# A change to a kernel

A Trainium2 kernel in raw Bass. Each change is traced through the code before it is run; then its result is given, and at the end why.

## The inputs

From the reference program:

~~~python
D_MODEL = 1024
BATCH = 1
SEQ = 512
DEPTH = 2
GRID_W = 64
CTX_LEN = 256
POOL_W = 256
POOL_WINDOWS = (2, 4, 8, 16)
POOL_GROUP = POOL_W // len(POOL_WINDOWS)
CONV_W = 256
CONV_K = 31
DIFF_W = 256
DIFF_HEADS = 4
DIFF_DH = DIFF_W // (2 * DIFF_HEADS)
NA_W = 256
NA_HEADS = 4
NA_DH = NA_W // NA_HEADS
NA_ROWS = 8
NA_COLS = 16
D_MIX = POOL_W + CONV_W + DIFF_W + NA_W
D_FF = 2816
N_MOD = 9
ROPE_BASE = 10000.0
EPS = 1e-6
LN_EPS = 1e-5
Q_BLOCK = 128
NEG_INF = -1e30
OFF_POOL = 0
OFF_CONV = OFF_POOL + POOL_W
OFF_DIFF = OFF_CONV + 2 * CONV_W
OFF_NA = OFF_DIFF + 3 * DIFF_W
D_IN = OFF_NA + 3 * NA_W
kernel_name = "hybrid_parallel_mixer_dit_block"
_drawn_inputs = setup_inputs
def setup_inputs(seed: int = 0) -> dict:
    key = jax.random.key(seed)
    ks = jax.random.split(key, 23)
    nrm = lambda k, shape, s: jax.random.normal(k, shape, jnp.float32) * s
    L, D = DEPTH, D_MODEL
    return {
        'x': nrm(ks[0], (BATCH, SEQ, D), 1.0),
        'c': nrm(ks[1], (BATCH, D), 1.0),
        'ctx': nrm(ks[2], (BATCH, CTX_LEN, D), 1.0),
        'c_ctx': nrm(ks[3], (D,), 1.0),
        'w_mod': nrm(ks[4], (L, D, N_MOD * D), 0.5 * D ** -0.5),
        'b_mod': nrm(ks[5], (L, N_MOD * D), 0.02),
        'g_norm': 1.0 + nrm(ks[6], (L, 3, D), 0.1),
        'ffn_in': nrm(ks[7], (L, 2, D, 2 * D_FF), D ** -0.5),
        'ffn_out': nrm(ks[8], (L, 2, D_FF, D), D_FF ** -0.5),
        'w_in': nrm(ks[9], (L, D, D_IN), D ** -0.5),
        'w_out': nrm(ks[10], (L, D_MIX, D), D_MIX ** -0.5),
        'pool_w': nrm(ks[11], (L, len(POOL_WINDOWS), POOL_GROUP, POOL_GROUP), POOL_GROUP ** -0.5),
        'pool_scale': 1.0 + nrm(ks[12], (L, POOL_W), 0.1),
        'conv_dw': nrm(ks[13], (L, CONV_K, CONV_W), CONV_K ** -0.5),
        'conv_dw_b': nrm(ks[14], (L, CONV_W), 0.02),
        'conv_ln_g': 1.0 + nrm(ks[15], (L, CONV_W), 0.1),
        'conv_ln_b': nrm(ks[16], (L, CONV_W), 0.02),
        'conv_pw': nrm(ks[17], (L, CONV_W, CONV_W), CONV_W ** -0.5),
        'conv_pw_b': nrm(ks[18], (L, CONV_W), 0.02),
        'diff_lambda': nrm(ks[19], (L, 4, DIFF_DH), 0.1),
        'diff_subln_g': 1.0 + nrm(ks[20], (L, 2 * DIFF_DH), 0.1),
        'na_rpb': nrm(ks[21], (L, NA_HEADS, 2 * NA_ROWS - 1, 2 * NA_COLS - 1), 0.1),
        'g_final': 1.0 + nrm(ks[22], (D,), 0.1),
    }
def setup_inputs(seed=0):
    import zlib
    import numpy as np
    out = dict(_drawn_inputs(seed))
    spreads = {}
    factors = {'pool_scale': 2.944,
     'conv_dw_b': 8.0,
     'conv_ln_g': 3.703,
     'conv_ln_b': 23.158,
     'conv_pw_b': 8.0,
     'diff_lambda': 5.851,
     'diff_subln_g': 3.66,
     'na_rpb': 45.157}
    for name, (base, spread) in spreads.items():
        noise = np.random.default_rng([zlib.crc32(name.encode()), seed]).standard_normal(out[name].shape)
        drawn = base * np.exp(spread * noise) if base else spread * noise
        out[name] = jnp.asarray(drawn.astype(out[name].dtype))
    for name, factor in factors.items():
        out[name] = (out[name] * factor).astype(out[name].dtype)
    return out
~~~

## The kernel

This version passes the check below. Parts that the changes do not touch are left out, as marked.

~~~python
import math
import numpy as np
import concourse.bass as bass
from concourse import mybir
F32 = mybir.dt.float32
F32R = mybir.dt.float32r
ALU = mybir.AluOpType
ACT = mybir.ActivationFunctionType
AX_X = mybir.AxisListType.X
P = 128
D = 1024
LAYERS = 2
LAT = 512
CTX = 256
TOK = LAT + CTX
# ... lines 16 to 36 left out
LAG = (4, 5)
# ... lines 38 to 57 left out
class Phase:
    def __init__(self, name, layer, half, group, pairs, kc, tokens, first):
        self.name, self.layer, self.half, self.group = name, layer, half, group
        self.pairs, self.kc, self.tokens, self.first = pairs, kc, tokens, first
        self.next_kc = 0
        self.after_norm = name == "mix_in" or name == "up" and group == 0
def plan_phases():
    out, unit = [], 0
    def add(name, layer, half, group, pairs, kc, tokens):
        nonlocal unit
        p = Phase(name, layer, half, group, pairs, kc, tokens, unit)
# ... lines 69 to 72 left out
    for layer in range(LAYERS):
        last = layer == LAYERS - 1
        for half in range(2):
            tokens = LAT if last and half == 1 else TOK
            for group in range(2):
                add("up", layer, half, group, FG, DC, tokens)
                add("down", layer, half, group, DC // 2, FG, tokens)
# ... lines 80 to 92 left out
def segments(p, mods):
    end = mods + p.after_norm
    out = [(0, 1, mods > 0 and not p.after_norm)]
    if end >= p.pairs - 1:
        out.append((1, p.pairs - 1, True))
    elif end > 1:
        out += [(1, end, True), (end, p.pairs - 1, False)]
    else:
        out.append((1, p.pairs - 1, False))
    return out + [(p.pairs - 1, p.pairs, end >= p.pairs)]
def attention_steps(with_ctx):
    out = []
    for pair in range(HEADS // 2):
        for t, c in [((0, 1), False), ((2, 3), False)] + [((0, 1), True)] * with_ctx:
            out += [("na", 2 * pair + odd, t, c, odd and t[0] == (0 if with_ctx else 2) and c == with_ctx) for odd in range(2)]
    for h in range(HEADS):
        tiles = [(t, False) for t in range(LAT // P)] + [(t, True) for t in range(CTX // P)] * with_ctx
        out += [("diff", h, (t,), c, n == len(tiles) - 1) for n, (t, c) in enumerate(tiles)]
    return out
def turned_at(steps, k):
    if 2 <= k < len(steps) + 2 and steps[k - 2][0] == "na":
        return k - 2
    if 3 <= k < len(steps) + 3 and steps[k - 3][0] == "diff":
# ... lines 116 to 126 left out
def value_jobs(with_ctx):
    jobs, at = [], 0
    for pair in range(HEADS // 2):
        for part in range(na_steps(with_ctx)):
            at += 2
            first = at + 2
            if not jobs:
                jobs.append(("na", pair, part, first + 1, 1))
            else:
                jobs.append(("na", pair, part, first, 1 if part == 2 else 2))
    for h in range(HEADS):
        at += LAT // P + with_ctx * (CTX // P)
        jobs.append(("diff", h, 0, at + 3, 3 + with_ctx if h < HEADS - 1 else 1))
    return jobs
def jobs_by(with_ctx, k):
    return sum(first + n <= k for *_, first, n in value_jobs(with_ctx))
def jobs_before(layer):
    return sum(len(value_jobs(n < LAYERS - 1)) for n in range(layer))
# ... lines 145 to 149 left out
SEMAPHORES = [
# ... lines 151 to 161 left out
    "scores", "neg_max", "exp", "stat", "sums_inverted", "probs", "half_scaled", "first_scaled", "na_hi", "na_lo", "turned", "probs_t", "pv", "head_out",
# ... lines 163 to 166 left out
        self.engine, self.sems, self.n = engine, sems, {}
    def wait(self, name, more=1):
# ... lines 169 to 175 left out
def trunk(nc, xT, cond, w_mod, b_mod, gains, g_final, w_up, w_down, w_in, w_out, pool_w, conv_pw,
          conv_vec, conv_taps, lam_in, subln, rpb, consts, rope, pool_inv, masks, out):
    sems = {name: nc.alloc_semaphore(name) for name in SEMAPHORES}
    cursor = [((nc.sbuf_base + 31) // 32) * 32]
    def place(name, shape, dtype=F32, at=None):
# ... lines 181 to 211 left out
    ones_r = place("ones_r", [P, P], F32R)
    ones = ones_r[:, :].bitcast(F32)
# ... lines 214 to 287 left out
    ps = nc.alloc_psum_tensor("ps", [P, 8 * 512], F32)
    slot = [ps[:, 0:1024], ps[:, 1024:2048]]
    turn = ps[:, 2048:3072]
    outs = ps[:, 3072:4096]
    roots = [turn[:, 0:LAT // 4], turn[:, LAT // 4:LAT // 2]]
    first_roots = [roots[0], outs[:, 1024 - LAT // 8:1024]]
    spread = [turn[:, LAT:2 * LAT], turn[:, LAT // 2:LAT]]
    mod_ps = outs[:, 0:2 * MOD_COLS // QUAD]
    mod_turn = outs[:, 2 * MOD_COLS:4 * MOD_COLS].rearrange("p (t c) -> p t c", t=2)
    first_ps = outs[:, 0:2 * MOD_COLS]
    first_out = [outs[:, 512 + 8 * j:520 + 8 * j].rearrange("p (w c t) -> p w c t", w=2, t=2) for j in range(MOD_FIRST // 2)]
    slot_free = ["slot_free0", "slot_free1"]
    raw_loaded = ["raw_loaded0", "raw_loaded1"]
    def probs_of(steps, k, s):
        j = k - sum(step[0] == "na" for step in steps)
# ... lines 303 to 311 left out
    def of_unit(s, tokens, flat):
        if flat or tokens < TOK:
            return slot[s][:, 0:tokens]
        return slot[s].rearrange("p (b c) -> p b c", b=2)[:, :, 0:EVEN]
# ... lines 316 to 339 left out
    def scores_before(layer):
        return sum(2 * len(attention_steps(n < LAYERS - 1)) for n in range(layer))
    def diff_scores(layer):
        return 2 * sum(s[0] == "diff" for s in attention_steps(layer < LAYERS - 1))
    def na_scores(layer):
        return 2 * HEADS * na_steps(layer < LAYERS - 1)
    def turned_before(layer):
        return sum(sum(len(s[2]) for s in attention_steps(n < LAYERS - 1)) for n in range(layer))
    with nc.Block() as block:
        @block.sync
        def _(sp):
            def load(dst, src, name="inputs"):
                sp.dma_start(dst, src).then_inc(sems[name], 16)
            def source(p, i, s):
                if p.name == "up":
                    return w_up[p.layer, p.half, p.group * FG + i, s]
                if p.name == "down":
                    return w_down[p.layer, p.half, p.group, 2 * i + s]
# ... lines 358 to 417 left out
            for half, (a, b, _) in enumerate(halves(LAT)):
# ... lines 419 to 423 left out
        def _(pool):
# ... lines 425 to 447 left out
            def mixer(layer, mods_before):
# ... lines 449 to 461 left out
                def step(instruction):
# ... lines 463 to 466 left out
                for c, inv in enumerate((act_buf, hid_buf)):
                    pool.wait_ge(sems[slot_free[c]], unit_pairs(layer, "mix_in") + POOL_U // 2 + 1)
                    u = z[:, POOL_U + c, :]
                    step(pool.memset(pool_a[:, :], 0.0))
                    step(pool.memset(pool_b[:, :], 0.0))
                    for a, b, at in parts:
                        step(pool.tensor_copy(pool_a[:, at:at + b - a], u[:, a:b]))
                    n = parts[-1][2] + parts[-1][1] - parts[-1][0] + PPAD
                    step(pool.tensor_tensor(pool_b[:, 1:n], pool_a[:, 0:n - 1], pool_a[:, 1:n], ALU.add))
                    if c == 0:
                        step(pool.tensor_tensor(pool_a[DH:P, 1:n - 1], pool_b[DH:P, 0:n - 2], pool_b[DH:P, 2:n], ALU.add))
                        halves = (pool_b, pool_a)
                    else:
                        step(pool.tensor_tensor(pool_a[:, 1:n - 1], pool_b[:, 0:n - 2], pool_b[:, 2:n], ALU.add))
                        step(pool.tensor_tensor(pool_b[:, 2:n - 2], pool_a[:, 0:n - 4], pool_a[:, 4:n], ALU.add))
                        step(pool.tensor_tensor(pool_a[DH:P, 4:n - 4], pool_b[DH:P, 0:n - 8], pool_b[DH:P, 8:n], ALU.add))
                        halves = (pool_b, pool_a)
                    for g, buf in enumerate(halves):
                        rows = slice(DH * g, DH * g + DH)
                        for a, b, at in parts:
                            step(pool.tensor_tensor(inv[rows, a:b], buf[rows, at:at + b - a], inv[rows, a:b], ALU.mult))
# ... lines 488 to 496 left out
                def mask_band(h):
                    m = mask[:, 1:2, :].to_broadcast([P, RPB_R - 1, GRID_W])
# ... lines 499 to 512 left out
                for k, (kind, h, tiles, ctx, last) in enumerate(steps):
# ... lines 514 to 529 left out
                    factor = nrsum[:, e - 1:e] if kind == "diff" else rsum[:, e:e + 1]
                    factor = factor.to_broadcast([P, keys.stop - keys.start])
                    probs = probs_of(steps, k, 1)
                    pool.tensor_tensor(probs[:, keys], probs[:, keys], factor, ALU.mult).then_inc(sems["half_scaled"], 1)
                    if kind == "diff":
# ... lines 535 to 541 left out
            for n_phase, (p, (b0, n)) in enumerate(zip(PHASES, MOD_PLAN)):
# ... lines 543 to 550 left out
                if p.name == "mix_out" or p.name == "down" and p.group == 1:
# ... lines 552 to 555 left out
        def _(act):
# ... lines 557 to 561 left out
                act.wait_ge(sems["unit_done"], 2 * i + (p.first + s + 1))
# ... lines 563 to 568 left out
            def root(tokens, half, sums=roots):
                a, b, _ = halves(tokens)[half]
# ... lines 571 to 603 left out
            def first_y():
                (a0, b0, _), (a1, b1, _) = halves(TOK)
# ... lines 606 to 637 left out
            def up(p, mods):
# ... lines 639 to 645 left out
                    act.wait_ge(sems["unit_done"], 2 * i + (p.first + 1))
# ... lines 647 to 650 left out
                    act.wait_ge(sems["slot_free1"], i + (pair0 + 1))
                    act.activation(h_hi[:, i, 0:n], hid_buf[:, 0:n], ACT.Copy).then_inc(sems["hidden_hi"], 1)
                act.wait_ge(sems["y_lo"], y_made[0])
                for a, b, _ in segments(p, mods):
# ... lines 655 to 660 left out
            def down(p, mods, squares):
# ... lines 662 to 671 left out
                for a, b, _ in segments(p, mods):
# ... lines 673 to 679 left out
            def down_last(p, norm):
                i, s0 = p.pairs - 1, ssq_made[0]
                (a0, b0, _), (a1, b1, _) = halves(p.tokens)
# ... lines 683 to 711 left out
                act.wait_ge(sems["unit_done"], 2 * i + (p.first + s + 1))
# ... lines 713 to 717 left out
            def mix_in(p):
# ... lines 719 to 725 left out
                def conv_root():
                    t.wait("conv_var")
                    act.activation(conv_quad[:, 0:n // 4], outs[:, 0:n // 4], ACT.Sqrt, bias=eps_t[:, 1:2], scale=1.0 / W).then_inc(sems["conv_sqrt"], 1)
# ... lines 729 to 760 left out
            def mixer(layer):
# ... lines 762 to 771 left out
                def pool_scale():
                    for c in range(WC):
                        t.wait("pool_mm")
                        act.activation(z[:, POOL_U + c, 0:n], (turn, outs)[c][:, 0:n], ACT.Identity,
                                       scale=cvecs[:, layer, 4, c:c + 1]).then_inc(sems["pool_out"], 1)
                def conv_bias(c):
                    t.wait("conv_pw")
                    act.activation(z[:, CONV_A + 2 * c, 0:n], outs[:, 0:n], ACT.Identity,
# ... lines 780 to 785 left out
                jobs = value_jobs(with_ctx)
                norm_at = None
                copied_at, done = {}, {}
                for n_job, (kind, h, part, first, n_iter) in enumerate(jobs):
                    c = 6 + h if kind == "na" else 4 + h // 2
                    copied_at = {at: chunk for at, chunk in copied_at.items() if chunk != c}
                    copied_at[first + n_iter - 1] = c
                    done[c] = n_job + 1
                def copy_out(c):
                    act.wait_ge(sems["pv"], jobs_before(layer) + done[c])
                    act.activation(mixed[c][:, 0:n], outs[:, 0:n], ACT.Copy).then_inc(sems["head_out"], 1)
                def exponentials(k, s):
                    kind, h, tiles, ctx, _ = steps[k]
                    keys = slice(LAT, TOK) if ctx else slice(0, TOK)
                    t.wait("neg_max")
                    free = k - 4 if k >= 4 and steps[k - 4][0] == "diff" else k - 2
                    if free >= 0 and (kind == "na" or steps[free][0] == "na" or free == k - 4):
# ... lines 803 to 805 left out
                    act.activation(probs_of(steps, k, s)[:, keys], slot[s][:, keys], ACT.Exp, bias=nmax[:, e:e + 1],
                                   accum_out=esum[:, e:e + 1]).then_inc(sems["exp"], 1)
                def copy_probs(k, q):
                    kind, h, tiles, ctx, last = steps[turned_at(steps, k)]
# ... lines 810 to 819 left out
                for k in range(len(steps) + 4):
# ... lines 821 to 861 left out
                    if copy_chunk is not None and copy_chunk != MIX_ORDER[-1]:
                        copy_out(copy_chunk)
                        if copy_chunk < 6:
                            t.wait("head_out")
                            act.activation(act_buf[:, 0:n], mixed[copy_chunk][:, 0:n], ACT.Square).then_inc(sems["head_sq"], 1)
                            norm_at = k + 1
                        else:
                            t.skip("head_out")
# ... lines 870 to 873 left out
                for n_made, m in enumerate(MIX_ORDER):
                    if n_made == DC // 2:
                        copy_out(MIX_ORDER[-1])
                        t.wait("head_out")
# ... lines 878 to 885 left out
            for p, (b0, mods) in zip(PHASES, MOD_PLAN):
                if p.name == "up":
                    up(p, mods)
                elif p.name == "down":
                    down(p, mods, squares=p.group == 1)
                    if p.group == 1:
# ... lines 892 to 899 left out
        def _(dve):
# ... lines 901 to 929 left out
            def mod_finish(b):
                dve.wait_ge(sems["mod_sum"], b - (MOD_FIRST - 1))
                dve.tensor_tensor(mod_diag[:, :, :], mod_ps.rearrange("p (n a) -> p n a", a=P // QUAD),
                                  quad_of[:, :].rearrange("p (n a) -> p n a", n=1).to_broadcast([P, 4, P // QUAD]),
# ... lines 934 to 937 left out
                dve.tensor_tensor(mod_vec[:, :, bass.ds(2 * b, 2)], mod_out[:, :].rearrange("p (t c) -> p t c", t=2),
                                  mod_bias[:, :, bass.ds(2 * b, 2)].to_broadcast([P, 2, 2]),
# ... lines 940 to 946 left out
            def invert_root(tokens, half):
                a, b, _ = halves(tokens)[half]
# ... lines 949 to 1001 left out
                    dve.wait_ge(sems["unit_done"], 2 * i + (p.first + 2))
# ... lines 1003 to 1009 left out
                                      ALU.mult).then_inc(sems["slot_free1"], 1)
# ... lines 1011 to 1022 left out
            def down(p, b0, mods, squares, gate):
# ... lines 1024 to 1027 left out
                if p.group == 0:
# ... lines 1029 to 1031 left out
                def body(i, ahead, with_mod, first):
                    if with_mod:
                        mod_block(b0 + i)
                    for s in range(2):
                        dve.wait_ge(sems["unit_done"], 2 * i + (p.first + s + 1))
                        for k, lo, hi, at in ((0, 0, EVEN, 0), (0, EVEN, LAT, LAT), (1, LAT, TOK, 2 * LAT - EVEN)) if n == TOK else ((0, 0, LAT, 0),):
                            ins = dve.scalar_tensor_tensor(x[:, 2 * i + s, lo:hi], slot[s][:, at:at + hi - lo],
# ... lines 1039 to 1057 left out
            def final_half(half):
                a, b, _ = halves(LAT)[half]
# ... lines 1060 to 1063 left out
            def down_last(p, b0, mods, norm):
# ... lines 1065 to 1070 left out
                def update(s, half):
# ... lines 1072 to 1074 left out
                    return dve.scalar_tensor_tensor(x[:, m, lo:hi], slot[s][:, at:at + hi - lo], gates[:, k, m:m + 1], x[:, m, lo:hi],
                                                    ALU.mult, ALU.add)
                def add_square(half):
                    lo, hi, _ = parts[half]
# ... lines 1079 to 1082 left out
                    dve.wait_ge(sems["unit_done"], 2 * i + p.first + s + 1)
# ... lines 1084 to 1122 left out
            def mix_in(p):
# ... lines 1124 to 1129 left out
                def convolve(n):
                    for _ in range(n):
# ... lines 1132 to 1153 left out
                def conv_center():
                    t.wait("conv_mean")
                    for c in range(WC):
                        for (a, b), at in zip(spans(n), (CONV_LAT, CONV_CTX)):
                            ins = dve.scalar_tensor_tensor(sq[c][:, a:b], outs[:, a:b], -1.0 / W, conv_acc[c][:, at], ALU.mult, ALU.add)
# ... lines 1159 to 1162 left out
                def conv_normalize():
                    t.wait("conv_spread")
                    for c in range(WC):
                        dve.tensor_tensor(sq[c][:, 0:n], sq[c][:, 0:n], outs[:, 0:n], ALU.mult).then_inc(sems["conv_norm"], 1)
                def copied(u):
                    dve.wait_ge(sems[slot_free[u % 2]], p.first // 2 + u // 2 + 1)
                for u in range(Z_UNITS):
# ... lines 1170 to 1181 left out
                    if u == CONV_G + 1:
                        copied(CONV_G)
                        copied(CONV_G + 1)
                        for c in range(WC):
                            for kind, (a, b) in kinds(TOK if with_ctx else LAT):
                                at = a + HALO * (kind + 1)
# ... lines 1188 to 1219 left out
            def mixer(p):
# ... lines 1221 to 1236 left out
                def maxima(k, s):
                    kind, h, tiles, ctx, _ = steps[k]
# ... lines 1239 to 1241 left out
                    dve.tensor_reduce(nmax[:, e:e + 1], slot[s][:, keys], AX_X, ALU.max,
                                      negate=True).then_inc(sems["neg_max"], 1)
                def invert_sums(k):
# ... lines 1245 to 1248 left out
                    if steps[k][0] == "diff":
# ... lines 1250 to 1257 left out
                def scale_probs(k):
                    kind, h, tiles, ctx, _ = steps[k]
# ... lines 1260 to 1263 left out
                    ins.then_inc(sems["first_scaled" if kind == "diff" else "probs"], 1)
# ... lines 1265 to 1270 left out
                def copy_second(k):
                    m = turned_at(steps, k)
                    if m is None or steps[m][0] != "na":
                        return
                    kind, h, tiles, ctx, last = steps[m]
# ... lines 1276 to 1285 left out
                for k in range(len(steps) + 4):
# ... lines 1287 to 1309 left out
                    if 2 <= k < len(steps) + 2:
                        kind, h, tiles, ctx, last = steps[k - 2]
                        if last and kind == "diff" and h == 1:
# ... lines 1313 to 1334 left out
                    ins = dve.scalar_tensor_tensor(scale1[:, tok, part], mod_vec[:, tok, DC + 2 * j:DC + 2 * j + 2], 1.0,
                                                   gain[:, 0, part], ALU.add, ALU.mult)
                ins.then_inc(sems["first_scale"], 1)
            def first_y():
                (a0, b0, _), (a1, b1, _) = halves(TOK)
                def low_parts(m):
                    t.wait("y_hi")
                    dve.scalar_tensor_tensor(y_lo[:, m, a0:b0], normed[m % 4][:, a0:b0], mod_vec[:, 0, m:m + 1],
                                             y_hi[:, m, a0:b0].bitcast(F32), ALU.add, ALU.subtract).then_inc(sems["y_lo"], 1)
                    t.wait("first_hi")
                    dve.scalar_tensor_tensor(y_lo[:, m, a1:b1], normed[m % 4][:, a1:b1], mod_vec[:, 1, m:m + 1],
                                             y_hi[:, m, a1:b1].bitcast(F32), ALU.add, ALU.subtract).then_inc(sems["y_lo"], 1)
                t.wait("spread0")
                t.wait("spread1")
                for m in range(DC):
                    if m % 2 == 0:
                        if m:
                            low_parts(m - 1)
                        first_mods(m // 2)
                        dve.wait_ge(sems["first_scale"], m // 2 + 1)
                    if m >= 4:
                        dve.wait_ge(sems["y_lo"], 2 * m - 6)
                    dve.scalar_tensor_tensor(normed[m % 4][:, a0:b0], x[:, m, a0:b0], scale1[:, 0, m:m + 1], spread[0][:, 0:b0 - a0],
                                             ALU.mult, ALU.mult).then_inc(sems["normed0"], 1)
                    dve.scalar_tensor_tensor(normed[m % 4][:, a1:b1], x[:, m, a1:b1], scale1[:, 1, m:m + 1], spread[1][:, 0:b1 - a1],
                                             ALU.mult, ALU.mult).then_inc(sems["normed1"], 1)
                    if m == 0:
                        first_split(0)
                        first_split(1)
                    if m % 2:
                        low_parts(m - 1)
                low_parts(DC - 1)
                y_made[0] += 2 * DC
            t.wait("first_in", 32)
            squares_made[0] += DC
            invert_root(TOK, 0)
            invert_root(TOK, 1)
            first_y()
            dve.wait_ge(sems["inputs"], 16 * 9)
            blocks = ident[:, :].rearrange("p (a q) -> p a q", q=QUAD)
            dve.tensor_reduce(quad_of[:, :], blocks, AX_X, ALU.add).then_inc(sems["quadsum"], 1)
            dve.tensor_reduce(mod_turn[:, 0, 0:QUAD], ident[:, :].rearrange("p (a q) -> p q a", q=QUAD), AX_X,
                              ALU.add).then_inc(sems["quadsum"], 1)
            dve.wait_ge(sems["quadsum"], 2)
            dve.tensor_copy(quadsum[:, :, :], mod_turn[:, 0:1, 0:QUAD].to_broadcast([P, P // QUAD, QUAD])).then_inc(sems["quadsum"], 1)
            for p, (b0, mods) in zip(PHASES, MOD_PLAN):
                if p.name == "up":
                    up(p, b0 - p.after_norm, mods)
                elif p.name == "down":
                    down(p, b0, mods, squares=p.group == 1, gate=2 if p.half == 0 else 8)
                    if p.group == 1:
                        down_last(p, b0, mods, next_norm(p))
                elif p.name == "mix_in":
                    mix_in(p)
                    mixer(p)
                else:
                    down(p, 0, 0, squares=True, gate=5)
                    down_last(p, 0, 0, next_norm(p))
            invert_root(LAT, 1)
            final_half(1)
        @block.tensor
        def _(pe):
            t = Tally(pe, sems)
            y_made, hidden, ssq_made, squares_made = [0], [0], [0], [0]
            def product(s, k, kc, rhs_hi, rhs_lo, ranges, opens=None, closes=None):
                opens = k == 0 if opens is None else opens
                closes = k == kc - 1 if closes is None else closes
                for n, (w, r) in enumerate(((w_hi, rhs_hi), (w_lo, rhs_hi), (w_hi, rhs_lo))):
                    for a, b, at in ranges:
# ... lines 1404 to 1409 stand in the diff
            def norm_reduce(tokens, half):
                a, b, _ = halves(tokens)[half]
                q = (b - a) // 4
                for src, last in ((ssq, False), (sq[1], True)):
                    pe.wait_ge(sems["square" if last else "sum_squares"], (squares_made if last else ssq_made)[0])
                    for g in range(4):
                        mm = pe.matmul(roots[half][32 * g:32 * g + 32, 0:q], ones[:, 0:32], src[:, a + q * g:a + q * g + q],
                                       start=not last, stop=last)
                mm.then_inc(sems["norm_sum"], 1)
            def norm_spread(tokens, half):
                a, b, _ = halves(tokens)[half]
                q = (b - a) // 4
                t.wait("rstd")
                for g in range(4):
                    row, rows = (pick[:, g - 1, :], P) if g else (ones[0:1, :], 1)
                    mm = pe.matmul(spread[half][:, q * g:q * g + q], row, rquads[half][0:rows, 0:q], start=True, stop=True)
                mm.then_inc(sems[f"spread{half}"], 1)
            def first_mods(j):
                for b in (j, MOD_FIRST // 2 + j):
                    pe.wait_ge(sems[f"mod_first{b}"], 16)
                if j:
                    pe.wait_ge(sems["first_rows"], j)
                else:
                    pe.wait_ge(sems["first_pad"], 15)
                for k in range(DC):
                    g = k % 4
                    mm = pe.matmul(first_ps[QUAD * g:QUAD * g + QUAD, :], cact_pad[:, k, :], mod_start[:, j::MOD_FIRST // 2, k, :],
                                   start=(k < 4), stop=(k >= 4))
                mm.then_inc(sems["first_sum"], 1)
            def first_turn(j):
                pe.wait_ge(sems["first_rows"], j + 1)
                for w in range(2):
                    for c in range(MOD_COLS // P):
                        at = MOD_COLS * w + P * c
                        mm = pe.matmul(first_out[j][:, w, c, :], first_rows[j % 2][:, at:at + P], kind_of[:, :], start=True, stop=True)
                mm.then_inc(sems["first_turn"], 1)
            def run_last(p, b0, with_mod, rhs_hi, rhs_lo):
                i = p.pairs - 1
                (a0, c0, _), (a1, c1, _) = halves(p.tokens)
                for s in range(2):
                    pe.wait_ge(sems["split_lo"], 2 * i + p.first + s + 1)
                    pe.wait_ge(sems[slot_free[s]], p.first // 2 + i)
                    for k in range(p.kc):
                        mm = product(s, k, p.kc, rhs_hi, rhs_lo, [(a0, c0, 0)])
                    mm.then_inc(sems["early_done"], 1)
                if with_mod:
                    mod_reduce(b0 + i)
                for s in range(2):
                    for k in range(p.kc):
                        if s == 0 and k == p.kc // 3:
                            ssq_made[0] += DC - 1
                            squares_made[0] += DC
                            norm_reduce(p.tokens, 0)
                        if s == 0 and k == p.kc // 3 + 5:
                            norm_spread(p.tokens, 0)
                        mm = product(s, k, p.kc, rhs_hi, rhs_lo, [(a1, c1, LAT)])
                    mm.then_inc(sems["unit_done"], 1)
                ssq_made[0] += 1
                squares_made[0] += 2
            def conv_mean(layer):
                pe.wait_ge(sems["conv_acc"], (layer + 1) * WC * CONV_K)
                for (a, b), at in zip(spans(TOK if layer < LAYERS - 1 else LAT), (CONV_LAT, CONV_CTX)):
                    for c in range(WC):
                        mm = pe.matmul(outs[:, a:b], ones[:, :], conv_acc[c][:, at], start=(c == 0), stop=(c == WC - 1))
                mm.then_inc(sems["conv_mean"], 1)
            def conv_variance(layer):
                t.wait("conv_sq", WC)
                q = (TOK if layer < LAYERS - 1 else LAT) // 4
                for c in range(WC):
                    for g in range(4):
                        mm = pe.matmul(outs[32 * g:32 * g + 32, 0:q], ones[:, 0:32], conv_square[c][:, q * g:q * g + q],
                                       start=(c == 0), stop=(c == WC - 1))
                mm.then_inc(sems["conv_var"], 1)
            def conv_spread(layer):
                t.wait("conv_rstd")
                q = (TOK if layer < LAYERS - 1 else LAT) // 4
                for g in range(4):
                    row, rows = (pick[:, g - 1, :], P) if g else (ones[0:1, :], 1)
                    for a, b in spans(TOK):
                        lo, hi = max(a, q * g), min(b, q * g + q)
                        if lo < hi:
                            mm = pe.matmul(outs[:, lo:hi], row, conv_quad[0:rows, lo - q * g:hi - q * g], start=True, stop=True)
                mm.then_inc(sems["conv_spread"], 1)
            def run(p, b0, mods, rhs_hi, rhs_lo, ready, made):
                pair0 = p.first // 2
                def body(i, first, with_mod, tokens):
                    def unit_ready(s):
                        pe.wait_ge(sems["split_lo"], 2 * i + (p.first + s + 1))
                        if pair0 or not first:
                            pe.wait_ge(sems[slot_free[s]], i + pair0)
                    if first and p is PHASES[0]:
                        for k in range(p.kc):
                            pe.wait_ge(sems[ready], made + 2 * k + 2)
                            for s in range(2):
                                if k == 0:
                                    unit_ready(s)
                                mm = product(s, k, p.kc, rhs_hi, rhs_lo, even_spans(tokens))
                                if k == p.kc - 1:
                                    mm.then_inc(sems["unit_done"], 1)
                            if k in (1, 3):
                                first_mods(2 + k // 2)
                            if k in (2, 4):
                                first_turn(1 + k // 2)
                        t.wait("inputs", 16 * 9)
                    elif first and p.after_norm:
                        parts = [h for h in halves(p.tokens) if h[1] <= tokens]
                        for half, (a, b, _) in enumerate(parts):
                            for step in range(LAG[half] + p.kc):
                                if half == 0 and step == 3 and pair0:
                                    norm_reduce(p.tokens, 1)
                                if half == 0 and step == 5 and pair0:
                                    norm_spread(p.tokens, 1)
                                for s, k in ((0, step), (1, step - LAG[half])):
                                    if 0 <= k < p.kc:
                                        if k == 0 and half == 0:
                                            unit_ready(s)
# ... lines 1526 to 1531 stand in the diff
                            pe.wait_ge(sems[ready], made + 2 * DC)
                    elif first and p.name == "mix_out":
                        middle = 5 if tokens == TOK else 6
                        t.wait("head_sq")
                        for s, lo, hi in ((0, 0, 2), (None, 0, 0), (0, 2, 4), (1, 0, 4), (0, 4, 7), (1, 4, middle), (0, 7, 8), (1, middle, 8)):
                            if s is None:
                                for a, b in spans(tokens):
                                    mm = pe.matmul(turn[:, a:b], pairsum[:, :], act_buf[:, a:b], start=True, stop=True)
                                mm.then_inc(sems["head_sum"], 1)
                                t.skip("head_sqrt")
                                continue
                            if lo == 0:
                                unit_ready(s)
                            for n in range(lo, hi):
                                if s == 0:
                                    pe.wait_ge(sems[ready], made + n + 1)
                                mm = product(s, MIX_ORDER[n], p.kc, rhs_hi, rhs_lo, even_spans(tokens), n == 0, n == DC - 1)
                            if hi == DC:
                                mm.then_inc(sems["unit_done"], 1)
                    else:
                        for s in range(2):
                            unit_ready(s)
                            for k in range(p.kc):
                                if first and s == 0:
                                    pe.wait_ge(sems[ready], made + k + 1)
                                mm = product(s, k, p.kc, rhs_hi, rhs_lo, even_spans(tokens))
                                if k == p.kc - 1:
                                    mm.then_inc(sems["unit_done"], 1)
                                if p.name == "mix_in" and isinstance(i, int):
                                    if (i, s, k) == (p.pairs - 2, 1, p.kc - 1):
                                        conv_mean(p.layer)
                                    if (i, s, k) == (p.pairs - 1, 0, p.kc - 1):
                                        conv_variance(p.layer)
                                    if (i, s, k) == (p.pairs - 1, 1, 3):
                                        conv_spread(p.layer)
                    if with_mod:
                        mod_reduce(b0 + i)
                if p.name == "mix_in":
                    parts = [(a, b, False, tokens) for a, b, tokens in z_segments(p.layer)]
                else:
                    parts = [(a, b, with_mod, p.tokens) for a, b, with_mod in segments(p, mods)]
                for a, b, with_mod, tokens in parts:
                    if p.name == "mix_in" and early_units((p.layer, 1)) and a == DIFF_K // 2:
                        pe.wait_ge(sems[ready], made + 2 * DC)
                    if b == p.pairs and (p.name == "mix_out" or p.name == "down" and p.group == 1):
                        run_last(p, b0, with_mod, rhs_hi, rhs_lo)
                    elif b - a == 1:
                        body(a, a == 0, with_mod, tokens)
                    else:
                        with loop(pe, a, b) as i:
                            body(i, False, with_mod, tokens)
            def mixer(layer):
                with_ctx = layer < LAYERS - 1
                n = TOK if with_ctx else LAT
                pairs_done = unit_pairs(layer, "mix_in") + Z_UNITS // 2
                def turn_values():
                    for k in range(TOK // P):
                        if k >= 2:
                            t.wait(("v_ready0", "v_ready1")[k % 2])
                        for c in range(2 * WC):
                            src = z[:, (DIFF_V, DIFF_V + 1, NA_V, NA_V + 1)[c], P * k:P * k + P]
                            mm = pe.transpose(turn[:, 512 * (k % 2) + P * c:512 * (k % 2) + P * c + P], src, ident[:, :])
                        mm.then_inc(sems["v_turned"], 1)
                def pool_products():
                    t.wait("v_ready0")
                    t.wait("v_ready1")
                    t.wait("mixer_weights", 16 * 5)
                    for c in range(WC):
                        t.wait("pool_d")
                        if c:
                            t.wait("conv_norm", WC)
                        for a, b in spans(n):
                            mm = pe.matmul((turn, outs)[c][:, a:b], pool_sb[:, c, :], z[:, POOL_U + c, a:b], start=True, stop=True)
                        mm.then_inc(sems["pool_mm"], 1)
                def conv_pointwise(m):
                    if m == 0:
                        t.wait("conv_act", WC)
                        t.wait("pool_out")
                    else:
                        t.wait("conv_out")
                    for a, b in spans(n):
                        for c in range(WC):
                            mm = pe.matmul(outs[:, a:b], pw_sb[:, c, P * m:P * m + P], sq[c][:, a:b],
                                           start=(c == 0), stop=(c == WC - 1))
# ... lines 1616 to 1621 stand in the diff
                        pe.wait_ge(sems[slot_free[s]], pairs_done)
                    if kind == "diff":
                        tile = tiles[0]
                        if tile == 0 and not ctx and s == 0:
                            pe.wait_ge(sems[f"stacked{h % 2}"], 16 * 12 * (2 * layer + h // 2 + 1))
                    else:
                        rows = slice(DH * (h % 2), DH * (h % 2) + DH)
                        q, key, tile = NA_Q + h // 2, NA_K + h // 2, tiles[s]
                    at = (LAT if ctx else 0) + P * tile
                    band = kind == "na" and not ctx
                    split = kind == "na" and h >= 2
                    if split:
                        pe.wait_ge(sems["na_lo"], 2 * (layer + 1))
                        for n_part, (left, right) in enumerate(((na_hi[0], na_hi[1]), (na_hi[0], na_lo[1]), (na_lo[0], na_hi[1]))):
                            for a, b in spans(TOK)[1 if ctx else 0:]:
                                mm = pe.matmul(slot[s][:, a:b], left[rows, at:at + P], right[rows, a:b],
                                               start=(n_part == 0), stop=(n_part == 2 and not (band and a == 0)))
                    for a, b in () if split else spans(TOK)[1 if ctx else 0:]:
                        if kind == "diff":
                            mm = pe.matmul(slot[s][:, a:b], stacks[h][s][0:3 * DIFF_DH, at:at + P],
                                           stacks[h][2 + s][0:3 * DIFF_DH, a:b], start=True, stop=True)
                        else:
                            mm = pe.matmul(slot[s][:, a:b], z[rows, q, at:at + P], z[rows, key, a:b],
                                           start=True, stop=not (band and a == 0))
                    if band:
                        if tile == 0:
                            pe.wait_ge(sems["band_ready"], HEADS * layer + h + 1)
                        j = GRID_H - 2 - 2 * tile
                        pe.wait_ge(sems["backward_r"], 1)
                        pe.matmul(slot[s][:, 0:LAT], backward_r[:, :], band_high[h % 2][:, j:j + GRID_H, :], start=False, stop=False)
                        mm = pe.matmul(slot[s][:, 0:LAT], backward_r[:, :], band_low[h][:, j:j + GRID_H, :], start=False, stop=True)
                    mm.then_inc(sems["scores"], 1)
                steps = attention_steps(with_ctx)
                conv_at = CONV_STEP
# ... lines 1656 to 1661 stand in the diff
                    share = -(-len(products) // n_iter)
                    products = products[share * i:share * (i + 1)]
                    if piece is None:
                        return products
                    middle = len(products) // 2
                    return products[middle:] if piece else products[:middle]
                def pair_values(pair, part, i, n_iter, piece):
                    a, b, of_ctx = PAIR_PARTS[part]
                    keys = range(LAT // P if of_ctx else 0, TOK // P)
                    for key in piece_of(keys, i, n_iter, piece):
                        for s in range(2):
                            col = W + DH * (2 * pair + s)
                            moving = ctx_probs[s][:, key - LAT // P, :] if of_ctx else probs_t[s][:, key, a:b]
                            mm = pe.matmul(outs[DH * s:DH * s + DH, a:b], v_sb[:, key, col:col + DH], moving,
                                           start=(key == keys[0]), stop=(key == keys[-1]))
                    if i == n_iter - 1 and piece != 0:
                        mm.then_inc(sems["pv"], 1)
                def head_values(h, part, i, n_iter, piece):
                    rows = slice(DH * (h % 2), DH * (h % 2) + DH)
                    products = [(key, False) for key in range(TOK // P)]
                    products += [(key, True) for key in range(LAT // P, TOK // P)] * with_ctx
                    for key, of_ctx in piece_of(products, i, n_iter, piece):
                        if of_ctx:
                            n_key = key - LAT // P
                            mm = pe.matmul(outs[rows, LAT:TOK], v_sb[:, key, DH * h:DH * h + DH], ctx_probs[h % 2][:, n_key, :],
                                           start=(n_key == 0), stop=(key == TOK // P - 1))
                        else:
                            mm = pe.matmul(outs[rows, 0:LAT], v_sb[:, key, DH * h:DH * h + DH], probs_t[h % 2][:, key, :],
                                           start=(key == 0), stop=(key == TOK // P - 1))
                    if i == n_iter - 1 and piece != 0:
                        mm.then_inc(sems["pv"], 1)
                tiles_turned = turned_before(layer)
                def transpose_probs(k, s):
                    kind, h, tiles, ctx, _ = steps[k]
                    if s == 0:
                        t.wait("probs")
                    else:
                        pe.wait_ge(sems["half_scaled"], scores_before(layer) // 2 + k + 1)
                    if tiles_turned:
                        pe.wait_ge(sems["probs_t"], tiles_turned)
                    probs = probs_of(steps, k, s)
                    for n_key, key in enumerate(range(LAT // P if ctx else 0, TOK // P)):
                        mm = pe.transpose(turn[:, P * n_key:P * n_key + P], probs[:, P * key:P * key + P], ident[:, :])
                    mm.then_inc(sems["turned"], 1)
                for k in range(len(steps) + 4):
                    turned = None if turned_at(steps, k) is None else steps[turned_at(steps, k)]
                    for s in range(2):
                        if k < len(steps):
                            scores(k, s)
                        if turned and s < len(turned[2]):
                            if k == 2 and s == 0:
                                t.wait("pool_out")
                            if k == sqrt_at and s == 0:
                                t.wait("head_sqrt")
                            transpose_probs(turned_at(steps, k), s)
                            tiles_turned += 1
                        if s == 0:
                            for kind, h, part, first, n_iter in jobs:
                                if first < k < first + n_iter:
                                    (pair_values if kind == "na" else head_values)(h, part, k - first, n_iter, 0)
                    if k == 0:
                        turn_values()
                    if k == 1:
                        pool_products()
                    if k in (conv_at, conv_at + 1):
                        conv_pointwise(k - conv_at)
                    if k == norm_at:
                        t.wait("head_sq")
                        pe.wait_ge(sems["probs_t"], tiles_turned)
# ... lines 1731 to 1734 left out
                    for kind, h, part, first, n_iter in jobs:
                        if first <= k < first + n_iter:
                            if k == first:
                                pe.wait_ge(sems["probs_t"], turned_before(layer) + tiles_of(first - (2 if kind == "na" else 3)))
                                if part == 0 and (kind == "na" or h % 2 == 0):
                                    t.wait("head_out" if kind == "diff" or h else "conv_out")
                            (pair_values if kind == "na" else head_values)(h, part, k - first, n_iter, None if k == first else 1)
                            if kind == "diff" and h == 1 and k == first + n_iter - 1:
                                norm_at = k + 1
                t.skip("head_out")
# ... lines 1745 to 1749 left out
            for m in range(DC):
                pe.wait_ge(sems["square"], m + 1)
                for half, (a, b, _) in enumerate(halves(TOK)):
# ... lines 1753 to 1768 left out
            for p, (b0, mods) in zip(PHASES, MOD_PLAN):
                if p.name in ("up", "mix_in", "mix_out"):
                    if p.name != "up" or p.group == 0:
# ... lines 1772 to 1780 left out
                else:
                    run(p, b0, mods, h_hi, h_lo, "hidden_lo", hidden[0] - FG)
                    if p.group == 1:
# ... lines 1784 to 1848 left out
def kernel(**inputs):
# ... lines 1850 to 1853 left out
    args = {k: nc.dram_tensor(f"in_{k}", a.shape, F32, kind="ExternalInput").ap() for k, a in arrays.items()}
    args["out"] = nc.dram_tensor("out_x", (P, DC, LAT), F32, kind="ExternalOutput").ap()
# ... lines 1856 to 1859 left out
~~~

## The check

Each version is built for the chip and then run in the instruction-level simulator with its race detector on. The run must end, and the outputs must be finite and agree with the reference within bounds. A version can fail by a data race, a semaphore race, a deadlock, NaN or inf, wrong values, a read of memory that it has not written, or a refusal by the build. The simulator fills memory that was never written with NaN and refuses most reads of bytes that still belong to an earlier tile. The race detector takes semaphore waits and drains, with what follows from them, as order. Queue order serves between TensorE's matmuls and transposes, except in the row-tile case below; on another engine it does not order a compute instruction's write after an earlier compute instruction's read, whatever the distance. It also counts as data races, when nothing orders them, two engines on one PSUM bank and 32-partition quadrant, reads included; two matmuls from different row tiles of one tiling mode into one bank and quadrant; and two Pool instructions in which different Q7 cores both read or both write the same 16 partitions, the cores being counted from each operand's start partition. A wait on an engine's compute instruction covers its earlier compute instructions. Most reads of SBUF or PSUM bytes last written under another tensor's name are refused, padding included.

## Change 1, to the kernel above

~~~diff
--- before.py
+++ after.py
@@ -1404,6 +1404,10 @@
                         mm = pe.matmul(slot[s][:, at:at + b - a], w[s][:, k, :], r[:, k, a:b],
                                        start=(opens and n == 0), stop=(closes and n == 2))
                 return mm
+            def keep_clock(s, n):
+                for _ in range(n):
+                    pe.matmul(slot[s][:, TOK:1024].rearrange("p (a q) -> p a q", a=2), ones_r[:, :],
+                              ones_r[:, :].rearrange("p (a q) -> p a q", a=1).to_broadcast([P, 2, P]), start=True, stop=True)
             def mod_reduce(b):
                 pe.wait_ge(sems["mod_quads"], b - (MOD_FIRST - 1))
                 pe.matmul(mod_ps, quadsum[:, :, :], mod_quads[:, :], start=True, stop=True).then_inc(sems["mod_sum"], 1)
@@ -1526,6 +1530,8 @@
                                         if s == 0:
                                             pe.wait_ge(sems[ready], made + half * DC + k + 1)
                                         mm = product(s, k, p.kc, rhs_hi, rhs_lo, [(a, b, a)])
+                                        if half == 0 and step < LAG[half]:
+                                            keep_clock(1, 2)
                                         if k == p.kc - 1 and half == len(parts) - 1:
                                             mm.then_inc(sems["unit_done"], 1)
                         if not early_units((p.layer, 1)) or p.name != "mix_in":
@@ -1616,6 +1622,8 @@
                     mm.then_inc(sems["conv_pw"], 1)
                 def scores(k, s):
                     kind, h, tiles, ctx, _ = steps[k]
+                    if k in sparse:
+                        keep_clock(s, 3)
                     if k:
                         t.wait("exp")
                     else:
@@ -1656,6 +1664,8 @@
                 pe.wait_ge(sems["rope_done"], layer + 1)
                 norm_at = sqrt_at = None
                 jobs = value_jobs(with_ctx)
+                working = {k for *_, first, n_iter in jobs for k in range(first, first + n_iter)}
+                sparse = {k for k in range(2, len(steps)) if k not in working}
                 def tiles_of(n):
                     return sum(len(step[2]) for step in steps[:n])
                 def piece_of(products, i, n_iter, piece):
~~~

### Trace

1. The hunks.
- Hunk 1 defines `keep_clock(s, n)`: n matmuls with `start=True, stop=True` into `slot[s][:, TOK:1024]`, reading `ones_r`, with no wait and no increment.
- Hunk 2 calls `keep_clock(1, 2)` in the `first and p.after_norm` branch of `run`, after `product`, when `half == 0 and step < LAG[0] = 4`.
- Hunk 3 calls `keep_clock(s, 3)` at the top of `scores(k, s)` for `k in sparse`, above `t.wait("exp")`.
- Hunk 4 defines `working` and `sparse` from `jobs`.

2. Addresses. `slot[0] = ps[:, 0:1024]` is banks 0 and 1, and `slot[1] = ps[:, 1024:2048]` is banks 2 and 3. TOK = 768, so the dummy writes `ps` columns 768..1023 (bank 1) for s = 0 and 1792..2047 (bank 3) for s = 1, on all 128 partitions. The scores occupy slot columns 0..767, so columns 512..767 share that bank.

3. Legality. The output is [128, 2, 128] fp32, 256 columns inside one bank. Both operands are F32R views of `ones_r` in SBUF, and the moving one is broadcast with step 0 on the middle dim. The Trainium skill does not say whether a step-0 moving dim is allowed. The passing `first_y` broadcasts only on VectorE, so a refusal stays a small open risk. The writer of `ones_r` is left out. `norm_reduce` reads the first 32 columns of the same bytes as `ones` on TensorE, under the same tensor name, and the first `after_norm` branch past `PHASES[0]` comes later in that queue.

4. Hunk 2, ordering. At step 0 the inner loop visits (0, 0) and (1, -4). For (0, 0), `unit_ready(0)` runs `pe.wait_ge(sems[slot_free[0]], i + pair0)`, then `product`, then `keep_clock(1, 2)` writes bank 3. `unit_ready(1)` is reached only at step 4, where (1, 0) first passes `0 <= k`. The dummies at steps 0..3 therefore precede the `slot_free1` wait. Who last read bank 3? The previous phase is `down` group 1 or `mix_out`, ending in `run_last`, whose second half writes slot columns from `LAT` on, in bank 3 for s = 1. VectorE reads it in `update(s, half)` as `slot[s][:, at:at + hi - lo]`. The wait at step 0, `pe.wait_ge(sems[ready], made + 1)`, covers y chunk 0 of half 0. `norm_reduce(p.tokens, 1)`, which waits on the half-1 squares, is placed only at step 3. Whether VectorE issues the half-1 update of slot 1 before that y chunk is decided in lines left out (1065 to 1122). The race is possible but not shown.

5. Hunk 2, written-bits. The Trainium skill, "PSUM — Partial Sum Buffer", states that a first matmul clears the bits of its whole bank on the quadrants written. Slot 1's own group opens at step 4 with `start=(opens and n == 0)`, after the last dummy at step 3. Slot 0's group in steps 0..3 lives in banks 0 and 1, so no open accumulation in banks 2 and 3 is cut.

6. Hunk 4, by hand for layer 0 (`with_ctx` true). `attention_steps` gives 2 × 3 × 2 = 12 na steps and 4 × 6 = 24 diff steps, so 36 in all. `na_steps` is left out, but `na_scores = 2 * HEADS * na_steps = 24` fixes it at 3. The na jobs are: first 5 (n 1), 6 (2), 8 (1), 10 (2), 12 (2), 14 (1). The diff jobs are: 21 (4), 27 (4), 33 (4), 39 (1). Then `working` = {5, 6, 7, 8, 10..14, 21..24, 27..30, 33..36, 39}, and `sparse` = {2, 3, 4, 9, 15..20, 25, 26, 31, 32}. Both names are bound before the `k` loop calls `scores`, so the closure resolves.

7. Hunk 3, ordering at k = 2, s = 0. ScalarE's `exponentials(1, 0)` reads `slot[0][:, keys]` with `keys = slice(0, TOK)` (step 1 is not ctx), which spans banks 0 and 1, and then increments `exp`. TensorE makes one `exp` wait per `scores` call with k > 0. `scores(1, 0)` waited for count 1 and `scores(1, 1)` for count 2, which are the exponentials of step 0. The exponential of (1, 0) is count 3, and that wait sits below `keep_clock(0, 3)`.

8. Does anything between `scores(1, 0)` and `scores(2, 0)` cover count 3? At k = 1, `turned_at` gives None. `pool_products` waits on `v_ready0`, `v_ready1`, `mixer_weights`, `pool_d` and `conv_norm`, and the positions of those increments are left out, so k = 2 stays open. At k = 16 the case is tighter. Between `scores(15, 0)` and `scores(16, 0)` TensorE waits `exp` for (14, 1), then `probs` and `probs_t` for `transpose_probs(12, 0)`. No job runs at 15 or 16. These waits concern steps 12 to 14 and earlier turned tiles, and no printed wait reaches `exp` of (15, 0). For s = 1 the wait in `scores(16, 0)` covers (15, 0) only, while `keep_clock(1, 3)` writes bank 3 as `maxima(15, 1)` on VectorE and `exponentials(15, 1)` on ScalarE may still read slot columns 512..767. TensorE writes and another engine reads the same bank and quadrants unordered. The skill page counts this as a collision even at disjoint columns, and the check counts it as a data race.

9. Weighing. No wait or increment changed, so a deadlock or a semaphore race is not introduced. The values survive, because the scores reopen with `start=True`. The unordered bank access of steps 7 and 8 is present on every schedule, and the possible race of step 4 would come earlier and is of the same kind. A refusal over the broadcast operand ranks below both. The version is expected to fail by a PSUM bank data race.

Verdict before the run: it fails with a data race (chance of passing: 4 in 100).

### Result

The version failed with a data race.

~~~text
PsumBankConflict: PSUM bank conflict (core 0): PE WRITE(ps) and the earlier DVE READ(ps) both use PSUM bank 3, partitions 0-31, and nothing orders them: the earlier instruction is DVE instruction #827 and engine PE is only synchronized with DVE instructions through #826.
Prior Instruction I-4837 : DVE TensorScalarPtr wait:S[unit_done]>=60 out=[dt.float32@x_49_set+5888:[[6144, 128], [1, 256]]] in=[dt.float32@ps_set+1536:[[4096, 128], [1, 256]], dt.float32@gates_72_set+15:[[16, 128], [1, 1]], dt.float32@x_49_set+5888:[[6144, 128], [1, 256]]] op0=AluOpType.mult reverse0=False op1=AluOpType.add reverse1=False apply_transpose=False is_tensor_scalar_addr=False is_scalar_tensor_tensor=True is_tensor_tensor_scan=False negate_second_output=False  update:S[slot_free1]++1
Current Instruction I-10073 :  PE Matmult out=[dt.float32@ps_set+1792:[[4096, 128], [1, 256]]] in=[dt.float32r@ones_r_74_set:[[128, 128], [0, 2], [1, 128]], dt.float32r@ones_r_74_set:[[128, 128], [1, 128]]] start_tensor_calc=True stop_tensor_calc=True tile_size=(128, 128) tile_position=(0, 0) 
~~~

## Trying a fix

Step 4: DVE #827 (I-4837, covered through #826) reads slot 1's columns 512..767 in bank 3 and raises `slot_free1`; the `keep_clock(1, 2)` matmul I-10073 runs before that wait. Slot 0's is already held, bank 1 idle. The dummies of steps 7 and 8 belong below the `exp` wait.

~~~diff
--- before.py
+++ after.py
@@ -1532,5 +1532,5 @@
                                         mm = product(s, k, p.kc, rhs_hi, rhs_lo, [(a, b, a)])
                                         if half == 0 and step < LAG[half]:
-                                            keep_clock(1, 2)
+                                            keep_clock(0, 2)
                                         if k == p.kc - 1 and half == len(parts) - 1:
                                             mm.then_inc(sems["unit_done"], 1)
@@ -1623,10 +1623,10 @@
                 def scores(k, s):
                     kind, h, tiles, ctx, _ = steps[k]
-                    if k in sparse:
-                        keep_clock(s, 3)
                     if k:
                         t.wait("exp")
                     else:
                         pe.wait_ge(sems[slot_free[s]], pairs_done)
+                    if k in sparse:
+                        keep_clock(s, 3)
                     if kind == "diff":
                         tile = tiles[0]
~~~

`unit_ready(0)` precedes the first dummy in bank 1. The message's +1536 and 256 columns put half 1 at token 512, so half 0's open group stays in bank 0 and no written-bits are cut. In `scores`, the `exp` wait covers the previous reader of the same slot, and the opening score matmul follows the dummies. No semaphore count changes. What remains is a left-out reader of bank 1 that `slot_free0` might not cover. Chance of passing: 90 in 100.

The patched version passed the check.

The run confirms the repair; the patched version was not run on a chip. It cures the fault, as slot 0's wait precedes its dummies. That `slot_free0` covers the last VectorE read of bank 1 rests on lines of `down_last` that are left out, and on the passing run. Moving the score dummies was not tested alone and gives up filling the `exp` wait. In the reason about half 1, +1536 alone gives only slot 1's column 512; the token follows from the 256 columns that end the 768 tokens, and the `x` offset agrees, 5888 = 7 × 768 + 512.

## Why change 1 failed

The rule that decides, from the check and the Trainium skill, "PSUM — Partial Sum Buffer": two engines on one bank and quadrant must be ordered, even at disjoint columns. Before the change, `unit_ready(1)` at step `LAG[0]` = 4 stood ahead of TensorE's first write to slot 1 in this branch. A chip would raise `PSUM_COLLISION` and could return wrong reads where the two overlap in time (not run on a chip).

The trace in hindsight. The verdict rested on steps 7 and 8, a race the run did not report. Step 4 named the reported pair but, with the deciding lines left out, called it "possible but not shown"; the message settles it as real.

Step 5 is false in "lives in banks 0 and 1": with 768 tokens the second half starts at column 512, so the first-half group is in bank 0 only. Step 8 is false in the order of "`exp` for (14, 1), then `probs`": `transpose_probs(12, 0)` comes before `scores(15, 1)` and its wait. Step 9's "present on every schedule" goes beyond what either run shows.

Step 6 recounts correctly. Steps 7 and 8 lean on the left-out bodies of `Tally.wait` and `turned_at`. Step 3's doubt closes for the build, which accepted the step-0 operand. Its appeal to `first_y` is unsupported: the printed lines of `first_y` hold no `to_broadcast`.

To carry over. When filler matmuls are added into unused PSUM columns, work out the bank and quadrants and check that a wait covering the last VectorE or ScalarE access there, read or write, stands before them in the TensorE queue, and that the next such access is ordered after them. In a lagged loop that wait can come several steps later for the second slot.
